# A change to a kernel

A Trainium2 kernel in Tile. Each change is traced through the code before it is run; then its result is given, and at the end why.

## The inputs

From the reference program:

~~~python
D_MODEL = 1024
BATCH = 1
SEQ = 1024
DEPTH = 1
GRID_W = 64
CTX_LEN = 256
HEAD_DIM = 64
A_HEADS = 8
A_KV_HEADS = 2
A_GROUPS = A_HEADS // A_KV_HEADS
B_HEADS = 8
B_KV_HEADS = 2
B_GROUPS = B_HEADS // B_KV_HEADS
WINDOW = 128
BLOCK = 128
ROPE_THETA = 10000.0
D_FF = 2816
CONV_WIDTH = 3
LN_EPS = 1e-5
QK_EPS = 1e-6
N_MOD = 6
DEEPNORM_ALPHA = (2.0 * DEPTH) ** 0.25
DEEPNORM_BETA = (8.0 * DEPTH) ** -0.25
OFF_QA = 0
OFF_KA = OFF_QA + A_HEADS * HEAD_DIM
OFF_VA = OFF_KA + A_KV_HEADS * HEAD_DIM
OFF_QB = OFF_VA + A_KV_HEADS * HEAD_DIM
OFF_KB = OFF_QB + B_HEADS * HEAD_DIM
OFF_VB = OFF_KB + B_KV_HEADS * HEAD_DIM
OFF_GA = OFF_VB + B_KV_HEADS * HEAD_DIM
OFF_GB = OFF_GA + D_MODEL
IN_COLS = OFF_GB + D_MODEL
kernel_name = "hybrid_window_axial_gqa_convffn_dit_layer"
_drawn_inputs = setup_inputs
def setup_inputs(seed: int = 0) -> dict:
    key = jax.random.key(seed)
    ks = jax.random.split(key, 24)
    f32 = jnp.float32
    def normal(k, shape, scale):
        return jax.random.normal(k, shape, f32) * scale
    L = DEPTH
    return {
        "x": normal(ks[0], (BATCH, SEQ, D_MODEL), 1.0),
        "c": normal(ks[1], (BATCH, D_MODEL), 1.0),
        "ctx": normal(ks[2], (BATCH, CTX_LEN, D_MODEL), 1.0),
        "c_ctx": normal(ks[3], (D_MODEL,), 1.0),
        "w_mod": normal(ks[4], (L, D_MODEL, N_MOD * D_MODEL), 0.5 * D_MODEL ** -0.5),
        "b_mod": normal(ks[5], (L, N_MOD * D_MODEL), 0.02),
        "w_in": normal(ks[6], (L, D_MODEL, IN_COLS), D_MODEL ** -0.5),
        "b_in": normal(ks[7], (L, IN_COLS), 0.02),
        "attn_sink": normal(ks[8], (L, A_HEADS), 0.5),
        "q_norm_g": 1.0 + normal(ks[9], (L, HEAD_DIM), 0.05),
        "k_norm_g": 1.0 + normal(ks[10], (L, HEAD_DIM), 0.05),
        "w_branch_a": normal(ks[11], (L, A_HEADS * HEAD_DIM, D_MODEL), (A_HEADS * HEAD_DIM) ** -0.5),
        "w_branch_b": normal(ks[12], (L, B_HEADS * HEAD_DIM, D_MODEL), (B_HEADS * HEAD_DIM) ** -0.5),
        "w_out": normal(ks[13], (L, D_MODEL, D_MODEL), DEEPNORM_BETA * D_MODEL ** -0.5),
        "ln1_g": 1.0 + normal(ks[14], (L, D_MODEL), 0.05),
        "ln1_b": normal(ks[15], (L, D_MODEL), 0.02),
        "w_up": normal(ks[16], (L, D_MODEL, 2 * D_FF), D_MODEL ** -0.5),
        "conv_w": normal(ks[17], (L, CONV_WIDTH, 2 * D_FF), CONV_WIDTH ** -0.5),
        "conv_b": normal(ks[18], (L, 2 * D_FF), 0.02),
        "w_down": normal(ks[19], (L, D_FF, D_MODEL), DEEPNORM_BETA * D_FF ** -0.5),
        "ln2_g": 1.0 + normal(ks[20], (L, D_MODEL), 0.05),
        "ln2_b": normal(ks[21], (L, D_MODEL), 0.02),
    }
def setup_inputs(seed=0):
    import zlib
    import numpy as np
    out = dict(_drawn_inputs(seed))
    spreads = {}
    factors = {'ctx': 8.0,
     'c_ctx': 4.175,
     'b_mod': 6.204,
     'b_in': 8.0,
     'attn_sink': 8.0,
     'q_norm_g': 8.0,
     'k_norm_g': 8.0,
     'w_branch_a': 3.036,
     'ln1_b': 2.857,
     'conv_b': 8.0,
     'ln2_b': 2.756}
    for name, (base, spread) in spreads.items():
        noise = np.random.default_rng([zlib.crc32(name.encode()), seed]).standard_normal(out[name].shape)
        drawn = base * np.exp(spread * noise) if base else spread * noise
        out[name] = jnp.asarray(drawn.astype(out[name].dtype))
    for name, factor in factors.items():
        out[name] = (out[name] * factor).astype(out[name].dtype)
    return out
~~~

## The kernel

This version passes the check below. Parts that the changes do not touch are left out, as marked.

~~~python
from contextlib import ExitStack
import concourse.bass as bass
import concourse.tile as tile
from concourse import mybir
from concourse._compat import with_exitstack
F32 = mybir.dt.float32
R32 = mybir.dt.float32r
AF = mybir.ActivationFunctionType
ALU = mybir.AluOpType
AX = mybir.AxisListType
P = 128
D = 1024
T = 1024
# ... lines 14 to 16 left out
HD = 64
NK = T + NC
FF = 2816
NF = FF // P
# ... lines 21 to 24 left out
HALF = 512
POOL_LO = (3,), (2, 6)
PLAG = 1, 2
VL = 1
NXT = 17
LAG = 3, 3
FILL_END = 26
XPOS = 2
SPAN = 0.8, 0.85
LN1_F = 3500.0, 2000.0, 2000.0
LN1_D = (2500.0, 2000.0, 2000.0, 2500.0), (2500.0, 2000.0, 1000.0, 700.0), (2500.0, 2000.0, 1000.0, 700.0)
LN2_D = 5000.0, 4000.0, 2500.0, 1500.0, 700.0
LN2_E = 3500.0, 3000.0, 1500.0, 800.0, 500.0
NCL = 3
BLD = 2400.0
LN2_S = slice(0, 512), slice(512, 768), slice(768, 1024)
S1 = 0, 1
KVB = 2
GORD = 3, 4, 4, 1, 4
PWB = 5
DAH = 3
D3AT = (7, 5), (7, 9), (4, 1), (4, 4), (4, 7), (4, 10), (5, 2)
NXS = 5
RAWB = 3
OTP = (0, 0),
OTO = (0, 0), (0, 1), (1, 0), (1, 1)
OTK = 4
PSU = 6, 7, 2, 3, 4, 5, 0, 1
PSO = 4, 5, 0, 1, 7, 6, 2, 3
UE = "vector", "vector", "vector", "vector", "vector", "gpsimd", "gpsimd"
LN2_P = 1, 2, 2
GAP = 1
LN1_S = slice(0, 512), slice(512, 768), slice(768, 1024)
VOFF = 0.0
VSPAN = 1.0
VSC = 0, 1
DNS = {u0 + 2 * n + (u0 == 20): (n, j0, j1) for u0, j0, j1 in ((16, 0, 4), (20, 4, 8), (24, 8, 11)) for n in range(3)}
@with_exitstack
def layer_kernel(
    ctx: ExitStack,
    tc: tile.TileContext,
    xT, ctxT, c_row, cc_row, wmodT, bmod, w_kv, w_qa, w_qb, w_g, b_kv, b_qa, b_qb, b_g,
    sink, qg, kg, w_a, w_b, w_out, ln1, ln2, ln2_row, w_up, conv, convb, w_dn,
    rope_c, rope_s, ident_in, mask_in, out,
):
    nc = tc.nc
    PSUM = bass.MemoryType.PSUM
    def split(src, hi, lo, hi_eng, lo_eng):
        if hi_eng is nc.scalar:
            nc.scalar.copy(hi, src)
# ... lines 75 to 78 left out
        lo_eng.tensor_tensor(out=lo, in0=src, in1=hi.bitcast(F32), op=ALU.subtract)
    def mm3(ps, a, b, start, stop, resumed=False):
        nc.tensor.matmul(ps, a[0], b[0], start=start, stop=False, skip_group_check=resumed)
        nc.tensor.matmul(ps, a[0], b[1], start=False, stop=False, skip_group_check=resumed)
        nc.tensor.matmul(ps, a[1], b[0], start=False, stop=stop, skip_group_check=resumed)
# ... lines 84 to 98 left out
    cvt = ctile([P, 8 * NF + 8], F32, "cvt")
    cvw, cvb = cvt[:, 0:6 * NF].rearrange("p (a b) -> p a b", b=3), cvt[:, 6 * NF:8 * NF]
# ... lines 101 to 107 left out
    dpool = ctx.enter_context(tc.tile_pool(name="dpool", bufs=1, space=bass.MemoryType.DRAM))
    NH = NF // 2
    td = [dpool.tile([P, 4, HALF], F32, tag=f"td{j}", name=f"td{j}") for j in range(NH)]
    g2d = [dpool.tile([P, T], F32, tag=f"g2{j}", name=f"g2d{j}") for j in range(NH)]
    zd = [dpool.tile([P, T], F32, tag=f"zd{f}", name=f"zd{f}") for f in range(KT)]
    sgd = [dpool.tile([P, T], F32, tag=f"sg{f}", name=f"sgd{f}") for f in range(2 * KT)]
    hp = tc.alloc_tile_pool(name="hp", bufs=1, side="left", reuse_waits="tile")
    hfree = [(hp, f"H{n}") for n in range(19)]
    hslot = {}
    def ht(name, shape=(P, T), dt=F32):
        hslot[name] = pool, tag = hfree.pop(0)
        return pool.tile(list(shape), dt, tag=tag, name=name, bufs=1)
    def hput(*names):
        for n in names:
            hfree.append(hslot.pop(n))
    qp = tc.alloc_tile_pool(name="qp", bufs=1, side="right", reuse_waits="tile")
    maskr = qp.tile([P, 2, P], R32, tag="mask", name="maskr")
    ph1 = tc.alloc_tile_pool(name="ph1", bufs=1, side="right", reuse_waits="tile")
    ps1 = tc.alloc_tile_pool(name="ps1", bufs=8, space=PSUM, reuse_waits="tile")
    def acc_tile(name, dt=F32):
        return ps1.tile([P, 512], dt, tag="acc", name=name)
    ropet = ht("ropet", (P, 2, NT, HD))
    ropec, ropes = ropet[:, 0], ropet[:, 1]
    gcol = ph1.tile([P, 2, HD], F32, tag="gcol", name="gcol")
    def pw(name, shape=(P, 512), dt=F32):
        return ph1.tile(list(shape), dt, tag="pw", name=name, bufs=PWB)
    def raw(name):
        return ph1.tile([P, 512], F32, tag="raw", name=name, bufs=RAWB)
    def wsplit(wr, nm, le="vector"):
# ... lines 137 to 144 left out
    hTp = tc.alloc_tile_pool(name="hTp", bufs=1, side="right", reuse_waits="tile")
    sc, scc = ht("sc"), ht("scc")
    def spread(dst, src, n):
        row = ht(f"row{n}")
        hput(f"row{n}")
        nc.scalar.dma_start(row, src.partition_broadcast(P))
        nc.scalar.activation(dst, row, AF.Silu)
    def tmp(name):
        t = ht(name)
        hput(name)
# ... lines 155 to 161 left out
    def load1(k):
        wm = []
        for j in (0, 1):
            w = tmp(f"wm{j}_{k}")
            nc.sync.dma_start(w, wmodT[j * 8 + k])
            wm.append(w)
# ... lines 168 to 172 left out
    def modulate(k):
        wm, x, wr = st1.pop(k)
# ... lines 175 to 178 left out
        hh = hTp.tile([P, T], R32, tag="hT", name=f"hh{k}", bufs=16)
        hl = hTp.tile([P, T], R32, tag="hT", name=f"hl{k}", bufs=16)
        a, b = modc[:, k:k + 1], modc[:, 8 + k:9 + k]
        for s in [slice(0, HALF), slice(HALF, T)] if k == 0 else [slice(0, T)]:
            nc.scalar.activation(hh[:, s], x[:, s], AF.Identity, bias=a, scale=b)
            nc.scalar.activation(x[:, s], x[:, s], AF.Identity, bias=a, scale=b)
            nc.vector.tensor_tensor(out=hl[:, s], in0=x[:, s], in1=hh[:, s].bitcast(F32), op=ALU.subtract)
# ... lines 186 to 221 left out
    def rope(eng, dst, src, H, cs, sn, nm, t1=None, t2=None):
# ... lines 223 to 233 left out
    def gfold(dst, gi, t, eng):
        eng.tensor_tensor(out=dst[:, 0], in0=ropec[:, t], in1=gcol[:, gi], op=ALU.mult)
        sv = ropes[:, t].rearrange("p (r a f) -> p r a f", r=2, a=2)
        gv = gcol[:, gi].rearrange("p (r a f) -> p r a f", r=2, a=2)
        dv = dst[:, 1].rearrange("p (r a f) -> p r a f", r=2, a=2)
        for a in (0, 1):
            eng.tensor_tensor(out=dv[:, :, a, :], in0=sv[:, :, a, :], in1=gv[:, :, 1 - a, :], op=ALU.mult)
    def rms_scale(x3, H, nm, sq, ss=None):
        nc.scalar.activation(sq.rearrange("p (h d) -> p h d", d=HD), x3, AF.Square)
        if ss is None:
            ss = ph1.tile([P, 8], F32, tag="ss", name=f"ss{nm}", bufs=4)[:, 0:H]
        nc.vector.tensor_reduce(out=ss, in_=sq.rearrange("p (h d) -> p h d", d=HD), axis=AX.X, op=ALU.add)
        nc.vector.tensor_scalar(out=ss, in0=ss, scalar1=1.0 / HD, scalar2=QK_EPS, op0=ALU.mult, op1=ALU.add)
        nc.gpsimd.tensor_tensor(out=ss, in0=ss, in1=mhalf[:, 0:H], op=ALU.pow)
        return ss
    def rms_apply(x3, H, ss):
        nc.vector.tensor_tensor(out=x3, in0=x3, in1=ss.unsqueeze(2).to_broadcast([P, H, HD]), op=ALU.mult)
    def q_evac(br, t, acc, bias):
        if t % 2 == 0:
            Q[br, t] = ht(f"Q{br}_{t}", (P, 2, 512))
# ... lines 254 to 261 left out
    def qpost(br, t):
        q = qtile(br, t)
        q3 = q.rearrange("p (h d) -> p h d", d=HD)
# ... lines 265 to 269 left out
        def s1():
            st["tb"] = ph1.tile([P, 2, HD], F32, tag="tb", name=f"tbq{t}", bufs=4)
            gfold(st["tb"], 0, t, nc.gpsimd)
            rms_scale(q3, 8, f"q{t}", sqq[0][:, t % 2], pqs[:, t])
            if t == NT - 1:
                sqq.clear()
                hput("sqq")
            nc.gpsimd.tensor_scalar(out=nqs[:, t], in0=pqs[:, t], scalar1=-1.0, scalar2=0.0, op0=ALU.mult, op1=ALU.add)
        def s2():
            tb = st["tb"]
            rope(nc.gpsimd if t % 3 == 2 else nc.vector, q, q, 8, tb[:, 0], tb[:, 1], f"q1_{t}")
        return [s1] + [lambda: None] * GAP + [s2]
    sqq = [ht("sqq", (P, 2, 512))]
# ... lines 283 to 286 left out
    def kv_alloc():
        KL.extend(ht(f"KL{h}", dt=R32) for h in range(4))
        KC.append(ht("KC", (P, 4, NC), R32))
        VT.extend(ht(f"VT{t}", (P, 2, 4, P), R32) for t in range(5))
    bias_kv = bias_tile(b_kv, "bias_kv")
    def kv_post(t, kv):
        st = {}
        kb = kv[:, 128:256].rearrange("p (h d) -> p h d", d=HD)
        def s1():
            vt = VT[t // 2][:, t % 2]
            v3 = kv[:, 256:512].rearrange("p (h d) -> p h d", d=HD)
            nc.scalar.copy(vt[:, :, 0:HD], v3)
# ... lines 299 to 301 left out
            if t < NT:
                st["tb"] = ph1.tile([P, 2, HD], F32, tag="tb", name=f"tbk{t}", bufs=4)
                gfold(st["tb"], 1, t, nc.vector)
                rope(nc.vector, kv[:, 0:128], kv[:, 0:128], 2, ropec[:, t], ropes[:, t], f"ka{t}", tp[0], tp[1])
            nc.gpsimd.tensor_tensor(out=vt[:, :, HD:P], in0=v3, in1=vt[:, :, 0:HD].bitcast(F32), op=ALU.subtract)
        def s2():
            rms_apply(kb, 2, st["ss"])
            tp = st["tp"]
            if t < NT:
                tb = st["tb"]
                rope(nc.vector, kv[:, 128:256], kv[:, 128:256], 2, tb[:, 0], tb[:, 1], f"kb{t}", tp[2], tp[3])
            else:
                nc.gpsimd.tensor_tensor(out=kb, in0=kb, in1=bc(gcol[:, 1], 2), op=ALU.mult)
            st["ks"] = ks = pw(f"ks{t}", (P, 4, P), R32)
            k3 = kv[:, 0:256].rearrange("p (h d) -> p h d", d=HD)
            split(k3, ks[:, :, 0:HD], ks[:, :, HD:P], nc.vector, nc.vector)
        def s3():
            ks = st["ks"]
            tr = acc_tile(f"ktr{t}", R32).rearrange("p (h q) -> p h q", h=4)
            for h in range(4):
                nc.tensor.transpose(tr[:, h], ks[:, h], identr)
            if t < NT:
                for h in range(4):
                    nc.scalar.copy(KL[h][:, t * P:(t + 1) * P], tr[:, h])
            else:
                nc.scalar.copy(KC[0][:, :, (t - NT) * P:(t - NT + 1) * P], tr)
        return [s1] + [lambda: None] * GAP + [s2, s3]
    class Unit:
        def __init__(self, br, i, g):
            self.br, self.i, self.g = br, i, g
            self.id = f"{br}_{i}_{g}"
            if br == 1:
                self.k0, self.w, self.nc_ = 0, T, 2
                self.kt = list(range(10))
# ... lines 336 to 340 left out
        def qprep(self, mk=None):
            nm = self.id
            q3 = qtile(self.br, self.i)[:, self.g * 256:(self.g + 1) * 256].rearrange("p (h d) -> p h d", d=HD)
            qs = qp.tile([P, 4, P], R32, tag="qs", name=f"qs{nm}", bufs=1)
            split(q3, qs[:, :, 0:HD], qs[:, :, HD:P], nc.gpsimd, nc.gpsimd)
            tr = (mk or pt_tile)(f"qtr{nm}", R32)
            for h in range(4):
                nc.tensor.transpose(tr[:, h * P:(h + 1) * P], qs[:, h], identr)
            q1 = qp.tile([P, 512], R32, tag="q1", name=f"q1{nm}", bufs=2)
            q2 = qp.tile([P, 512], R32, tag="q2", name=f"q2{nm}", bufs=2)
            nc.scalar.copy(q1, tr)
            nc.sync.dma_start(q2[0:HD].bitcast(F32), q1[HD:P].bitcast(F32))
            nc.sync.dma_start(q2[HD:P].bitcast(F32), q1[0:HD].bitcast(F32))
            self.q = q1, q2
        def qk(self, o, h, ks, stop=True):
            hs = slice(h * P, (h + 1) * P)
            nc.tensor.matmul(o, self.q[0][:, hs], ks, start=True, stop=False)
            nc.tensor.matmul(o, self.q[1][:, hs], ks, start=False, stop=stop)
        def begin(self):
            self.nm = small(f"nm_{self.id}", (P, 4))
            self.sm = small(f"sm_{self.id}", (P, 4))
            self.other = negsink[:, self.g * 4:self.g * 4 + 4]
        def qscale(self, t):
            return t[:, self.i, self.g * 4:self.g * 4 + 4]
        def soft(self, s, p, h, nm, sm, scale):
            nc.scalar.activation(p, s, AF.Exp, bias=nm[:, h:h + 1], scale=scale, accum_out=sm[:, h:h + 1])
        def lat(self, h):
            kh = self.br * 2 + self.g
            s = None if self.w == 256 and h in S1 else s_tile(f"s{self.id}_{h}")
# ... lines 370 to 395 left out
            hs = slice(h, h + 1)
            p = p_tile(f"p{self.id}_{h}")[:, 0:T if self.br else self.w + NC]
            nc.vector.tensor_scalar(out=p, in0=o, scalar1=self.qscale(nqs)[:, hs] if self.br else -1.0,
                                    scalar2=self.other[:, hs], op0=ALU.mult, op1=ALU.min, accum_out=self.nm[:, hs])
# ... lines 400 to 415 left out
        def norm(self):
            hc = slice(self.g * 4, self.g * 4 + 4)
            f = small(f"f_{self.id}", (P, 4))
            if self.br:
                nc.vector.tensor_tensor(out=f, in0=self.nm, in1=self.other, op=ALU.subtract)
# ... lines 421 to 431 left out
        def rows(self):
# ... lines 433 to 436 left out
            nc.scalar.copy(row, tr[0:4, 0:P])
            dn = dpool.tile([4, P], F32, tag=f"dn{self.id}", name=f"dn{self.id}")
            tokens.append(f"dn{self.id}")
            nc.sync.dma_start(dn, row)
            for a in range(2):
                nc.sync.dma_start(self.rb[a * HD:(a + 1) * HD],
                                  dn.rearrange("(b a) q -> a b q", a=2)[a].partition_broadcast(HD))
# ... lines 444 to 454 left out
        def value_steps(self):
# ... lines 456 to 458 left out
            def tr_step(n):
# ... lines 460 to 465 left out
                if pooled:
                    rw = att.tile([P, 512], F32, tag="ptr", name=f"prw{nm}_{n}", bufs=2)
                    nc.scalar.copy(rw, tr)
                    split(rw, hi, lo, nc.gpsimd, nc.gpsimd)
                else:
                    nc.scalar.copy(hi, tr)
                    nc.vector.tensor_tensor(out=lo, in0=tr, in1=hi.bitcast(F32), op=ALU.subtract)
                parts[n] = hi, lo
                return pooled
            def av_step(n):
# ... lines 476 to 479 left out
                hi, lo = parts.pop(n)
# ... lines 481 to 536 left out
    def prefetch(gi, k):
        if gi == "g":
            hs = []
# ... lines 540 to 545 left out
        nm, src, tiles = groups[gi]
# ... lines 547 to 563 left out
        for _ in range(min(int(total * span[0] / span[1] + 0.01) - n, len(late))):
# ... lines 565 to 571 left out
    def gate(f, hf):
        ps = acc_tile(f"g{f}_{hf}")
# ... lines 574 to 583 left out
        nc.scalar.activation(sg, ps, AF.Sigmoid, bias=bgc[:, f:f + 1])
# ... lines 585 to 612 left out
    for n, (gi, k) in enumerate(order):
# ... lines 614 to 622 left out
        nm, src, tiles = groups[gi]
# ... lines 624 to 636 left out
        if k == KT - 1:
            for t in tiles:
                if gi < 2:
                    kv = ph1.tile([P, 512], F32, tag="kv", name=f"kv{t}", bufs=KVB)
                    nc.vector.tensor_tensor(out=kv, in0=acc[t], in1=bias_kv, op=ALU.add)
                    queue.append(kv_post(t, kv))
                else:
                    q_evac(0, t, acc[t], bias_qa)
                    queue.append(qpost(0, t))
# ... lines 646 to 651 left out
    hput("ropet")
# ... lines 653 to 656 left out
    hTp.release()
    ph1.release()
    ps1.release()
    opool = tc.alloc_tile_pool(name="opool", bufs=1, side="left", reuse_waits="tile")
# ... lines 661 to 666 left out
    att = tc.alloc_tile_pool(name="att", bufs=1, side="right", reuse_waits="tile")
    ps2 = tc.alloc_tile_pool(name="ps2", bufs=1, space=PSUM, reuse_waits="tile")
    def pt_tile(name, dt=F32):
        return ps2.tile([P, 512], dt, tag="pt", name=name, bufs=3)
    def s_tile(name):
        return ps2.tile([P, T], F32, tag="s", name=name, bufs=2)
    def p_tile(name):
        return att.tile([P, T], F32, tag="p", name=name, bufs=8)
    def small(name, shape):
        return att.tile(list(shape), F32, tag=name.split("_")[0], name=name,
# ... lines 677 to 691 left out
    def branch_steps(br, wsrc, halves, wpool, engs, f2s=range(4)):
# ... lines 693 to 701 left out
        def grp(f, hf, mk):
            if (br, f) not in bT:
                bT[br, f] = ht(f"bT{br}_{f}")
# ... lines 705 to 707 left out
            ps = mk(f"b{br}_{f}_{hf}")
            for j in range(4):
                k = (f % 2) * 4 + j
                a = O[br, hf, 0, j // 2][:, j % 2], O[br, hf, 1, j // 2][:, j % 2]
                mm3(ps, (wh[:, k], wl[:, k]), a, j == 0, j == 3)
            nc.vector.tensor_tensor(out=b, in0=ps, in1=b, op=ALU.mult)
        for f2 in f2s:
            steps.append(lambda f2=f2: ld(f2, f"{f2}_{halves[0]}"))
            for f in (2 * f2, 2 * f2 + 1):
                for hf in halves:
                    steps.append(lambda f=f, hf=hf: grp(f, hf, pt_tile))
        return steps
    def done(br, i, g):
        if g and i % 2:
            hput(f"Q{br}_{i - 1}")
        if g and i == NT - 1:
            hput(f"KL{br * 2}", f"KL{br * 2 + 1}")
# ... lines 725 to 727 left out
    for u in range(nu + 1):
        vs = []
        while vq and (vq[0] <= u - VL or vq[0] >= 16 or u >= 17):
            vs += units[vq.pop(0)].value_steps()
        ss = []
        if u < nu:
            ss = units[u].score_steps()
            if u + 2 < nu:
                ss.append(units[u + 2].qprep)
# ... lines 737 to 744 left out
        fs = [fill.pop(0) for _ in range(nf)]
# ... lines 746 to 748 left out
        for lst, of, sp in ((ss, 0.0, SPAN[u >= 17]), (vs, VOFF, VSPAN), (fs, 0.0, 1.0)):
            for n, st_ in enumerate(lst):
                seq.append((of + sp * (n + 0.5) / len(lst), st_))
        for _, st_ in sorted(seq, key=lambda e: e[0]):
# ... lines 753 to 755 left out
        if u < nu:
            vq.append(u)
            done(units[u].br, units[u].i, units[u].g)
    av_issue(True)
    nc.sync.dma_start(cvw, conv)
    nc.sync.dma_start(cvb, convb)
    hput("KC", *[f"VT{t}" for t in range(5)])
    for st_ in first[1:]:
        st_()
    ps2.release()
    att.release()
    qp.release()
    za = tc.alloc_tile_pool(name="za", bufs=1, side="right", reuse_waits="tile")
    wq = tc.alloc_tile_pool(name="wq", bufs=1, side="right", reuse_waits="tile")
    ps3 = tc.alloc_tile_pool(name="ps3", bufs=1, space=PSUM, reuse_waits="tile")
    hfree += [(za, f"Z{n}") for n in range(16)]
    def tm(name, dt=F32, w=T):
        return post.tile([P, w], dt, tag="m", name=name, bufs=4)
    def big(name):
        return ps3.tile([P, T], F32, tag="big", name=name, bufs=3)
    def sml(name, w=512):
        return ps3.tile([P, w], F32, tag="sml", name=name, bufs=2)
    def weight(src, nm, n=8, tag="w", he=None, le=None, rtag="raw"):
        if rtag:
            r = post.tile([P, 8, P], F32, tag=rtag, name=f"r{nm}", bufs=3)[:, 0:n]
        else:
            r = ht(f"r{nm}", (P, n, P))
            hput(f"r{nm}")
        nc.sync.dma_start(r, src)
        if tag is None:
            h, l = (ht(f"{a}{nm}", (P, n, P), R32) for a in "hl")
        else:
            pool = wq if tag == "w" else post
            h, l = (pool.tile([P, 8, P], R32, tag=tag, name=f"{a}{nm}", bufs=4)[:, 0:n] for a in "hl")
# ... lines 790 to 793 left out
    def gemm(ps, w, a, n, halves=(0, 1)):
        for k in range(n):
            for hf in halves:
                s = hsl(hf)
                mm3(ps[:, s], (w[0][:, k], w[1][:, k]), (a[k][0][:, s], a[k][1][:, s]), k == 0, k == n - 1)
# ... lines 799 to 804 left out
    def wout_start(f, rtag="raw"):
        wts[f] = weight(w_out[f], f"wo{f}", 8, tag=None if f < 4 else "wd" if f & 2 else "w", he=nc.scalar,
                        le=nc.vector, rtag=rtag)
        for hf in (0, 1):
            if f < 4:
                zt_[f, hf] = ht(f"z{f}_{hf}", (P, 2, HALF))
# ... lines 811 to 813 left out
    def merge(f):
        m = bT[0, f]
        nc.vector.tensor_tensor(out=m, in0=m, in1=bT[1, f], op=ALU.add)
        mh, ml = ht(f"mh{f}", dt=R32), ht(f"ml{f}", dt=R32)
        split(m, mh, ml, nc.scalar, nc.vector)
        hput(f"bT0_{f}", f"bT1_{f}")
        mrg.append((mh, ml))
# ... lines 821 to 823 left out
    for f in range(2, KT):
        bT[1, f] = ht(f"bT1_{f}")
        nc.sync.dma_start(bT[1, f], sgd[KT + f])
        w = wb[f // 2]
        ps = big(f"b1_{f}")
        for j in range(4):
            k = (f % 2) * 4 + j
            for hf in (0, 1):
                a = O[1, hf, 0, j // 2][:, j % 2], O[1, hf, 1, j // 2][:, j % 2]
                mm3(ps[:, hsl(hf)], (w[0][:, k], w[1][:, k]), a, j == 0, j == 3)
        nc.vector.tensor_tensor(out=bT[1, f], in0=ps, in1=bT[1, f], op=ALU.mult)
# ... lines 835 to 839 left out
    opool.release()
    post = tc.alloc_tile_pool(name="post", bufs=1, side="left", reuse_waits="tile")
# ... lines 842 to 846 left out
    def tiny(name):
        return post.tile([P, 8], F32, tag="tiny", name=name, bufs=6)
    def diag(cols, n, nm):
        dg = tm(f"dg{nm}", w=HALF).rearrange("p (a b) -> p a b", b=P)
# ... lines 851 to 854 left out
    def ln_flush():
        while sqs:
            sqs.pop(0)()
    def ln_add(zf, zs, zq, s, first, nm, qe, se):
        w = s.stop - s.start
        ln_flush()
        if first:
            nc.scalar.activation(zq[:, s], zf, AF.Square)
            nc.gpsimd.tensor_scalar(out=zs[:, s], in0=zf, scalar1=1.0, scalar2=0.0, op0=ALU.mult, op1=ALU.add)
            return
        q = tm(f"sq{nm}", w=w)
        nc.scalar.activation(q, zf, AF.Square)
        se.tensor_tensor(out=zs[:, s], in0=zs[:, s], in1=zf, op=ALU.add)
        sqs.append(lambda: qe.tensor_tensor(out=zq[:, s], in0=zq[:, s], in1=q, op=ALU.add))
    pend = []
    clock = [0.0]
    def tick(n):
        clock[0] += n
        while pend and clock[0] >= pend[0][0]:
            d, fn = pend.pop(0)
            clock[0] -= d
            fn()
        if not pend:
            clock[0] = 0.0
    def drain(keep=0):
        while len(pend) > keep:
            pend.pop(0)[1]()
            clock[0] = 0.0
    def ln_steps(zs, zq, s, nm, emit, first, gap, gap1, gap2, each, pm=2, order=range(KT)):
        w = s.stop - s.start
        n = w // P
        bcs = []
        sv = []
        def stats():
# ... lines 889 to 891 left out
            st = sml(f"st{nm}")
# ... lines 893 to 899 left out
            nc.vector.scalar_tensor_tensor(out=rs[:, 0:n], in0=mv[:, n:2 * n], scalar=LN_EPS, in1=m2[:, 0:n],
                                           op0=ALU.add, op1=ALU.subtract)
            nc.gpsimd.tensor_tensor(out=rs[:, 0:n], in0=rs[:, 0:n], in1=mhalf[:, 0:n], op=ALU.pow)
            nc.vector.tensor_tensor(out=mr[:, 0:n], in0=mv[:, 0:n], in1=rs[:, 0:n], op=ALU.mult)
        def diags():
            bcs.extend(diag(c[:, 0:n], n, f"{a}{nm}") for a, c in zip("rm", sv[2:]))
        def cast():
            both = sml(f"bc{nm}") if 2 * w <= HALF else None
            for i, a in enumerate("rm"):
                ps = sml(f"bc{a}{nm}")[:, 0:w] if both is None else both[:, i * w:(i + 1) * w]
                nc.tensor.matmul(ps, onesf, bcs[i], start=True, stop=True)
                o = post.tile([P, HALF], F32, tag="mrs", name=f"{a}b{nm}", bufs=2)[:, 0:w]
                nc.scalar.copy(o, ps)
                bcs[i] = o
        def apply(f):
            zf = zv(f, s)
            nc.vector.tensor_tensor(out=zf, in0=zf, in1=bcs[0], op=ALU.mult)
            e = nc.vector if (f + 1) % pm else nc.gpsimd
            e.tensor_tensor(out=zf, in0=zf, in1=bcs[1], op=ALU.subtract)
            emit(f, s)
        return [(first, stats), (gap, diags), (gap1, cast)] + [(gap2 if n == 0 else each, lambda f=f: apply(f))
                                                for n, f in enumerate(order)]
    zs, zq = tm("zs1"), tm("zq1")
    def wout_z(f, s, ps, first):
        nc.vector.scalar_tensor_tensor(out=zv(f, s), in0=ps, scalar=modc[:, 16 + f:17 + f], in1=zv(f, s),
                                       op0=ALU.mult, op1=ALU.add)
        ln_add(zv(f, s), zs, zq, s, first, f"a{f}_{s.start}", nc.vector,
               nc.vector if s.start else nc.gpsimd)
    tp = {}
    def affine(o, f, src):
# ... lines 930 to 932 left out
    def sub(e, o, a, b, op=ALU.subtract):
        e.tensor_tensor(out=o, in0=a, in1=b, op=op)
    def emit1(f, s):
# ... lines 936 to 938 left out
        if c.start == 0:
            tp["B", f, hf] = ht(f"B{f}_{hf}", (P, 2, HALF), R32)
        t = tp["B", f, hf]
        z = zv(f, s)
        v = z
        if hf:
            if f < 4 and c.start == 0:
                tp["v", f] = ht(f"v{f}", (P, 2, HALF))
            v = tp["v", f % 4][:, f // 4, c]
            o = z
        else:
            o = ht(f"zo{f}", (P, w))
            hput(f"zo{f}")
# ... lines 952 to 960 left out
        if f >= 4 and s.stop == T:
            hput(f"z{f - 4}_1")
    def build(k):
        (b11, b21), (b12, b22) = [[z[:, a] for a in (0, 1)] for z in (zt_[k, 0], tp["v", k])]
        st = {}
        def parts(a, e):
            for p in "hl":
                tp[a + p, k] = ht(f"T{a}{p}_{k}", (P, 2, HALF), R32)
            nc.scalar.copy(tp[a + "h", k], st[a])
            sub(e, tp[a + "l", k], st[a], tp[a + "h", k].bitcast(F32))
        def s1():
            st["13"] = t = tm(f"t13_{k}").rearrange("p (a q) -> p a q", a=2)
            sub(nc.vector, t[:, 1], b12, b11)
            sub(nc.gpsimd, t[:, 0], b22, b12)
        def s2():
            st["24"] = t = tm(f"t24_{k}").rearrange("p (a q) -> p a q", a=2)
            sub(nc.vector, t[:, 1], b22, st["13"][:, 1])
            sub(nc.gpsimd if k % 2 else nc.vector, t[:, 0], b21, t[:, 1])
            hput(f"z{k}_0", f"v{k}")
        return [s1, s2, lambda: parts("13", nc.vector), lambda: parts("24", nc.vector)]
    def opnd(name, k):
        if name[0] == "B":
            t = tp["B", k + 4 * (name[1] == "2"), int(name[2]) - 1]
# ... lines 984 to 991 left out
    upw = {}
    def ring(name, shape, dt=R32, which=None):
        pool, tag = ((wq, "w"), (post, "wd"))[npair[0] % 2 if which is None else which]
        npair[0] += which is None
        return pool.tile(list(shape), dt, tag=tag, name=name, bufs=4)
    def wring(src, nm, n=8, le=None, which=None):
        r = post.tile([P, 8, P], F32, tag="raw", name=f"r{nm}", bufs=3)[:, 0:n]
# ... lines 999 to 1002 left out
    def up_weights(j, gv, which=None):
        upw[j, gv] = wring(w_up[2 * j + gv], f"wu{gv}_{j}", le=nc.vector, which=which)
    def y_pair(f, s, first=False):
        w = s.stop - s.start
        ps = big(f"y{f}_{s.start}_{w}")
        for a in (0, 1):
            mm_ticked(ps[:, a * HALF:a * HALF + w], wts[f + a], mrg, s)
        for a in (0, 1):
            wout_z(f + a, s, ps[:, a * HALF:a * HALF + w], first and a == 0)
    def ln1(si):
        return ln_steps(zs, zq, LN1_S[si], f"a{si}", emit1, LN1_F[si], *LN1_D[si], order=(0, 4, 1, 5, 2, 6, 3, 7))
    order = ctx.enter_context(ExitStack())
    order.enter_context(tc.manual_schedule(engines={mybir.EngineType.PE}))
# ... lines 1016 to 1020 left out
    pend += ln1(0)
    for f in (0, 2):
        y_pair(f, hsl(1), f == 0)
        hput(*[f"{a}wo{f + n}" for n in (0, 1) for a in "hl"])
    for f in (4, 6):
        for si in (1, 2):
            y_pair(f, LN1_S[si])
            if f == 6:
                pend += ln1(si)
        if f == 4:
            up_weights(0, 0, 0)
            up_weights(0, 1, 0)
    hput(*[f"m{a}{f}" for f in range(KT) for a in "hl"])
    def dsrc(p, k):
        w = w_dn[k], w_dn[NH + k]
        lo, hi = slice(0, 4), slice(4, 8)
        return {1: (w[0][:, lo], td[k][:, 0]), 6: (sd.get((2, k)), td[k][:, 2]),
                2: (w[1][:, lo], g2d[k][:, 0:HALF]), 7: (sd.get((3, k)), td[k][:, 3]),
                4: (w[1][:, hi], td[k][:, 2]), 5: (sd.get((1, k)), td[k][:, 1]),
                3: (sd.get((4, k)), g2d[k][:, HALF:T])}[p]
    def dload(p, k, mk):
# ... lines 1042 to 1044 left out
        pool, tag, bufs = (post, "raw", 3) if n < 3 else (*xs[n - 3], 1)
# ... lines 1046 to 1058 left out
    def dnext():
        if len(dq) < DAH and dseq:
            dq.append(dload(*dseq.pop(0), ring))
    prods = {"A11": "B11", "S2": "T2", "S1": "T1", "S3": "T3", "A12": "B21", "S4": "B22", "A22": "T4"}
    wsrc, wtile, wraw = {}, {}, {}
    ups = {}
    def conv3(t, u, c):
        nc.scalar.activation(t, u, AF.Identity, bias=cvb[:, c:c + 1], scale=cvw[:, c, 1:2])
        nc.vector.scalar_tensor_tensor(out=t[:, 1:T], in0=u[:, 0:T - 1], scalar=cvw[:, c, 0:1], in1=t[:, 1:T],
                                       op0=ALU.mult, op1=ALU.add)
        nc.vector.scalar_tensor_tensor(out=t[:, 0:T - 1], in0=u[:, 1:T], scalar=cvw[:, c, 2:3],
                                       in1=t[:, 0:T - 1], op0=ALU.mult, op1=ALU.add)
    def twice(a, n=2):
        return a.unsqueeze(1).to_broadcast([P, n, HALF])
    def gated(j, tg, tv):
        lo, hi = tg[:, 0:HALF], tg[:, HALF:T]
        if j < NH:
            nc.vector.tensor_tensor(out=tg, in0=tg, in1=tv, op=ALU.mult)
            nc.vector.tensor_tensor(out=tv[:, 0:HALF], in0=lo, in1=hi, op=ALU.add)
            nc.sync.dma_start(td[j][:, 0], lo)
            nc.sync.dma_start(td[j][:, 3], hi)
            nc.sync.dma_start(td[j][:, 1:3], twice(tv[:, 0:HALF]))
        else:
            nc.vector.scalar_tensor_tensor(out=tg, in0=tg, scalar=-1.0, in1=tv, op0=ALU.mult, op1=ALU.mult)
            nc.sync.dma_start(g2d[j - NH], tg)
            nc.gpsimd.dma_start(td[j - NH][:, 2:4], twice(hi), accum_op=ALU.add)
    def up_start(j, gv):
        if (j, gv) not in ups:
            if (j, gv) not in upw:
                up_weights(j, gv)
            ups[j, gv] = big(f"u{gv}_{j}"), upw.pop((j, gv)), set()
        return ups[j, gv]
    def up_mm(j, gv, slices):
        ps, w, done = up_start(j, gv)
        for s in slices:
            if s.start in done:
                continue
            done.add(s.start)
            hf = s.start // HALF
            c = slice(s.start - hf * HALF, s.stop - hf * HALF)
            for k in range(KT):
                t = tp["B", k, hf]
                mm3(ps[:, s], (w[0][:, k], w[1][:, k]), (t[:, 0, c], t[:, 1, c]), k == 0, k == KT - 1)
                tick((s.stop - s.start) / 0.8)
    def up_conv(j):
        cv = []
        for gv in (0, 1):
            up_mm(j, gv, [hsl(0), hsl(1)])
            if gv == 0:
                hslot[f"c0_{j}"] = pool, tag = cs[j % 2]
                t = pool.tile([P, T], F32, tag=tag, name=f"c0_{j}", bufs=1)
            else:
                t = ht(f"c1_{j}")
            conv3(t, ups.pop((j, gv))[0], gv * NF + j)
            cv.append(t)
        nc.scalar.activation(cv[0], cv[0], AF.Silu)
        gated(j, *cv)
        hput(f"c1_{j}")
    up_weights(1, 0, 1)
    up_weights(1, 1, 1)
    for j, gv in ((0, 0), (0, 1), (1, 0)):
        up_start(j, gv)
    for si, s in enumerate(LN1_S):
        drain((len(LN1_S) - 1 - si) * (KT + 3))
        for j, gv in ((0, 0), (0, 1), (1, 0)):
            up_mm(j, gv, [s])
            if s.stop == T:
                ups[j, gv][2].add(HALF)
    cs = [hfree.pop(0) for _ in range(2)]
    for k in range(4):
        pend += [(BLD, fn) for fn in build(k)]
    for j in range(NCL):
        up_conv(j)
    drain()
    hput(*[f"B{k}_1" for k in range(4)])
    ps3.release()
    ps3 = tc.alloc_tile_pool(name="ps3u", bufs=1, space=PSUM, reuse_waits="tile")
    ubanks = list(PSU)
    def bank(name):
        n = ubanks.pop(0)
        ubanks.append(n)
        return ps3.tile([P, HALF], F32, tag=f"u{n}", name=name)
    for n in range(8):
        ps3.tile([P, HALF], F32, tag=f"u{n}", name=f"u{n}")
    def wload(j):
        wraw[j] = [post.tile([P, 8, P], F32, tag="raw", name=f"ru{gv}_{j}", bufs=3) for gv in (0, 1)]
        for gv in (0, 1):
            nc.sync.dma_start(wraw[j][gv], w_up[2 * j + gv])
        (a11, a12), (_, a22) = [[r[:, 4 * n:4 * n + 4].rearrange("p a b -> p (a b)") for n in (0, 1)]
                                for r in wraw[j]]
        wsrc[j, "A11"], wsrc[j, "A12"], wsrc[j, "A22"] = a11, a12, a22
    def wsums(j, mk):
        (a11, a12), (a21, a22) = [[r[:, 4 * n:4 * n + 4].rearrange("p a b -> p (a b)") for n in (0, 1)]
                                  for r in wraw.pop(j)]
        s12, s34 = (mk(f"s{a}_{j}").rearrange("p (a b) -> p a b", a=2) for a in ("12", "34"))
        for o, a, b, op in ((s12[:, 0], a21, a22, ALU.add), (s12[:, 1], s12[:, 0], a11, ALU.subtract),
                            (s34[:, 0], a11, a21, ALU.subtract), (s34[:, 1], a12, s12[:, 1], ALU.subtract)):
            sub(nc.gpsimd, o, a, b, op)
        wsrc.update({(j, "S1"): s12[:, 0], (j, "S2"): s12[:, 1], (j, "S3"): s34[:, 0], (j, "S4"): s34[:, 1]})
    def pairs(j, *names):
        for n in names:
            if (j, n) not in wsrc:
                continue
            pool, tag = ((wq, "w"), (post, "wd"))[npair[0] % 2]
            npair[0] += 1
            t = wtile[j, n] = pool.tile([P, 2, HALF], R32, tag=tag, name=f"w{n}_{j}", bufs=4)
            split(wsrc.pop((j, n)), t[:, 0], t[:, 1], nc.scalar, getattr(nc, UE[list(prods).index(n)]))
    def prod(j, n, o, start, stop):
        w = wtile.pop((j, n))
        for k in range(4):
            c = slice(k * P, (k + 1) * P)
            mm3(o, (w[:, 0, c], w[:, 1, c]), opnd(prods[n], k), start and k == 0, stop and k == 3, not start)
            tick(HALF / 0.8)
    def add(o, p, q, e=nc.vector):
        e.tensor_tensor(out=o, in0=p, in1=q, op=ALU.add)
    lohalf, hihalf = slice(0, HALF), slice(HALF, T)
    def up_tile(j):
        a, b, c, d = (bank(f"{n}{j}") for n in "abcd")
        pv = ht(f"pv{j}", (P, 2, HALF))
        pe, ve = pv[:, 0], pv[:, 1]
        ug, uv, tv = (ht(f"{n}{j}") for n in ("ug", "uv", "tv"))
        pool, tag = cs[j % 2]
        tg = pool.tile([P, T], F32, tag=tag, name=f"tg{j}", bufs=1)
        prod(j, "A11", a, True, True)
        nc.scalar.copy(pe, a)
        prod(j, "S2", b, True, True)
        add(ve, b, pe)
        prod(j, "S1", c, True, True)
        nc.scalar.copy(uv[:, hihalf], c)
        pairs(j, "A12", "S4", "A22")
        if j + 1 < NF:
            wload(j + 1)
            wsums(j + 1, tm)
        prod(j, "S3", d, True, True)
        add(uv[:, hihalf], d, uv[:, hihalf])
        add(uv[:, hihalf], uv[:, hihalf], ve, nc.gpsimd)
        pairs(j + 1, "A11")
        prod(j, "A12", a, False, True)
        nc.scalar.copy(ug[:, lohalf], a)
        prod(j, "S4", c, False, True)
        add(ug[:, hihalf], c, ve)
        conv3(tg, ug, j)
        nc.scalar.activation(tg, tg, AF.Silu)
        pairs(j + 1, "S2", "S1", "S3")
        prod(j, "A22", d, False, True)
        add(uv[:, lohalf], d, ve)
        conv3(tv, uv, NF + j)
        gated(j, tg, tv)
        hput(*[f"{n}{j}" for n in ("pv", "ug", "uv", "tv")])
    wload(NCL)
    wsums(NCL, tm)
    pairs(NCL, "A11", "S2", "S1", "S3")
    for j in range(NCL, NF):
        if j == NF - 1:
            dnext()
        up_tile(j)
    hput(*[f"B{f}_0" for f in range(KT)], *[f"B{f}_1" for f in range(4, KT)],
         *[f"T{a}_{k}" for k in range(4) for a in ("13h", "13l", "24h", "24l")])
    hfree += cs
    def emit2(f, s):
        w = s.stop - s.start
        t = ht(f"of{f}_{s.start}", (P, w))
        hput(f"of{f}_{s.start}")
# ... lines 1222 to 1228 left out
    def accum_affine(f, s, src, neg):
        t = tm(f"ya{f}", w=HALF)
# ... lines 1231 to 1233 left out
    ps3.release()
    ps4 = tc.alloc_tile_pool(name="ps4", bufs=1, space=PSUM, reuse_waits="tile")
    banks = list(PSO)
    def sml(name, w=512):
        n = banks.pop(0)
        banks.append(n)
# ... lines 1240 to 1244 left out
    d3, evict, after = [], [], []
    h0, h1 = hsl(0), hsl(1)
    def product(p):
# ... lines 1248 to 1250 left out
        for k in range(NH):
            dnext()
            dnext()
            if (p, k) in D3AT:
                d3.append(dload(3, len(d3), ht))
            if evict and (k % 2 or p == 5):
                evict.pop(0)()
            if not evict and after:
                after.pop()()
            h, l = dq.pop(0)
# ... lines 1261 to 1265 left out
    nmod = post.tile([P, 8], F32, tag="nmod", name="nmod")
    nc.vector.tensor_scalar(out=nmod, in0=modc[:, 40:48], scalar1=-1.0, scalar2=None, op0=ALU.mult)
    hfree[:] = hfree[7:] + hfree[:7]
    xs += [hfree.pop(0) for _ in range(NXS)]
    lnr = ht("lnr", (P, 2, HALF)), ht("lnr2", (P, 2, HALF))
    for k in range(4):
        for hf in (0, 1):
            zt_[k, hf] = ht(f"zz{k}_{hf}", (P, 2, HALF))
    u2 = [ht(f"u2{n}", (P, 2, HALF)) for n in (0, 1)]
    u2 = [u2[f // 2][:, f % 2] for f in range(4)]
    u3 = [ht(f"u3{n}", (P, 2, HALF)) for n in (0, 1)]
    u3 = [u3[f // 2][:, f % 2] for f in range(4)]
    zs2, zq2 = tm("zs2"), tm("zq2")
# ... lines 1279 to 1281 left out
    for p in (1, 6, 2, 7, 4, 5):
# ... lines 1283 to 1292 left out
        def ev(f, o, p=p):
            if p == 1:
                nc.scalar.copy(u2[f], o)
            elif p == 6:
                accum(f, h0, u2[f], False)
                nc.vector.tensor_tensor(out=u2[f], in0=u2[f], in1=o, op=ALU.subtract)
# ... lines 1299 to 1302 left out
            elif p == 7:
# ... lines 1304 to 1306 left out
                if f == 3:
                    hput("u20", "u21", "u30", "u31")
# ... lines 1309 to 1315 left out
        if p == 4:
            after.append(lambda: pend.extend(ln_steps(zs2, zq2, h0, "b0", emit2, *LN2_D, LN2_P[0])))
# ... lines 1318 to 1320 left out
    hfree += xs
# ... lines 1322 to 1330 left out
    pr = [ht(f"pr{n}", (P, 4, w)) for n in range(4)]
# ... lines 1332 to 1335 left out
    zero4 = post.tile([P, 8], F32, tag="zero4", name="zero4")
# ... lines 1337 to 1393 left out
    drain(OTK)
# ... lines 1395 to 1410 left out
    drain()
# ... lines 1412 to 1417 left out
def _arrange(i):
# ... lines 1419 to 1447 left out
    cs = np.concatenate([np.cos(ar), np.cos(ar), np.cos(ac), np.cos(ac)], 1).astype(np.float32)
# ... lines 1449 to 1510 left out
~~~

## The check

Each version is built for the chip and then run in the instruction-level simulator with its race detector on. The run must end, and the outputs must be finite and agree with the reference within bounds. A version can fail by a data race, a semaphore race, a deadlock, NaN or inf, wrong values, a read of memory that it has not written, or a refusal by the build. The simulator fills memory that was never written with NaN and refuses most reads of bytes that still belong to an earlier tile. Tile gives a tile its slot at its first write; tiles of one tag take their slots in the order in which the code first writes them, while other ready work may be reordered; a deadlock over slots is found when the kernel is built. The race detector takes semaphore waits and drains, with what follows from them, as order. Queue order serves between TensorE's matmuls and transposes, except in the row-tile case below; on another engine it does not order a compute instruction's write after an earlier compute instruction's read, whatever the distance. It also counts as data races, when nothing orders them, two engines on one PSUM bank and 32-partition quadrant, reads included; two matmuls from different row tiles of one tiling mode into one bank and quadrant; and two Pool instructions in which different Q7 cores both read or both write the same 16 partitions, the cores being counted from each operand's start partition. A wait on an engine's compute instruction covers its earlier compute instructions. Most reads of SBUF or PSUM bytes last written under another tensor's name are refused, padding included.

## Change 1, to the kernel above

~~~diff
--- before.py
+++ after.py
@@ -354,7 +354,8 @@
             self.q = q1, q2
         def qk(self, o, h, ks, stop=True):
             hs = slice(h * P, (h + 1) * P)
-            nc.tensor.matmul(o, self.q[0][:, hs], ks, start=True, stop=False)
+            nc.tensor.matmul(o, self.q[0][0:HD, hs], ks[0:HD], start=True, stop=False)
+            nc.tensor.matmul(o, self.q[0][HD:P, hs], ks[HD:P], start=False, stop=False)
             nc.tensor.matmul(o, self.q[1][:, hs], ks, start=False, stop=stop)
         def begin(self):
             self.nm = small(f"nm_{self.id}", (P, 4))
~~~

### Trace

1. The single hunk, in `Unit.qk`: the matmul `self.q[0][:, hs]` × `ks` with K=128 becomes two matmuls with K=64. The first uses partitions 0:64 with `start=True`, the second partitions 64:128 with `start=False`. Both write the same PSUM output `o`. The `self.q[1]` matmul is unchanged. Touched: `q1` (pool `qp`, tag `q1`, [128, 512] R32), the key operand `ks`, and `o`. No new tile, tag or semaphore.

2. What do the operands hold? `split(q3, qs[:, :, 0:HD], qs[:, :, HD:P], ...)` puts hi in columns 0:64 and lo in columns 64:128. After `nc.tensor.transpose(tr[:, h * P:(h + 1) * P], qs[:, h], identr)` and `nc.scalar.copy(q1, tr)`, `q1` has qhi on partitions 0:64 and qlo on 64:128. The two DMAs into `q2` swap the halves. Keys follow the same layout through `split(k3, ks[:, :, 0:HD], ks[:, :, HD:P], ...)` and the copies into `KL[h]` and `KC[0]`. All 128 partitions of `q1` are written by one copy under the name `q1{nm}`, so the new slices read nothing unwritten.

3. Is the arithmetic kept? The old first matmul gives the sum over partitions 0..127 of q1·k, which is qhi·khi + qlo·klo. The new pair gives qhi·khi from partitions 0..63, then adds qlo·klo from 64..127. The `q2` matmul adds qlo·khi + qhi·klo. The terms are the same up to fp32 summation order.

4. Are the accumulation flags right? The first matmul has `start=True`, clears the written-bits of the bank on the quadrants it writes, and sets them on its columns. M is the free size of the stationary operand, `hs` = 128 columns, so all four quadrants are written. The second matmul, `start=False`, finds the bits set on the same columns and adds. The group still has one start and one stop, and taken in sequence it gives the right sum.

5. Are the operands legal? For h=0, `hs` = 0:128; for h=1, 128:256; for h=3, 384:512, within the 512 columns of `q1`. First matmul: stationary [64, 128] and moving [64, N], both starting at partition 0. Second: both start at partition 64. The Trainium skill, page "TensorE: Matmul & The Clock Gate", states that the row of the tile position follows the start partition of the SBUF operands and must be 0, 32, 64 or 96. Here 0 and 64 qualify, and the two operands agree in each instruction. The callers of `qk` are in lines left out. `ks[0:HD]` slices dim 0, the partition dimension that the old matmul contracted over with 128 entries. On a float32r matmul at K=64 from row 64, the Trainium skill does not say; the printed lines show no ground for a refusal.

6. Neighbours on TensorE. For the first unit, h=0, the queue holds M1 (rows 0:64, tile position (0,0), size 64×128), M2 (rows 64:128, tile position (64,0), size 64×128), and M3 (full 128×128). M1 and M2 share a tiling mode and sit in different row tiles. Both write `o`, so they hit the same bank, the same columns and quadrants 0 to 3. The pair repeats in every call of `qk`, for h=0..3 in the first, middle and last units alike.

7. Does anything order M2 after M1? The TensorE page states that matmuls start and end in program order, but also that matmuls in distinct row groups run concurrently, starting a few nanoseconds apart. The Trainium skill, page "PSUM — Partial Sum Buffer", states that different row tiles may not access one bank at the same time, and that software must synchronise them. It reports error 1004 from four columns up, and silently wrong sums below that. Tile gives two TensorE instructions queue order only, and that order does not suffice across row tiles of one tiling mode that write one PSUM bank and quadrant. M1 and M2 are adjacent lines on one tile `o`. No wait, drain or instruction of another engine lies between them. Their inputs `q1` and `ks` are the same tiles, so no separate data wait for M2 depends on M1's completion. The check names exactly this pair as a data race.

8. Remaining places. M2 to M3 changes tiling mode, which falls outside the rule for row tiles of one mode. No instruction is removed, so no wait is lost. Pool sizes and slot order are unchanged, which excludes a space refusal or a slot deadlock.

9. Forecast. Values, flags and written bytes hold. The unordered pair M1/M2 into one bank and quadrant is certain on every schedule and arises at the first `qk` call. A build refusal of the tiled float32r form would come earlier but has no support in the printed lines. The expected first failure is a data race, as a PSUM bank conflict between row tiles.

Verdict before the run: it fails with a data race (chance of passing: 6 in 100).

### Result

The version failed with a data race.

~~~text
PsumBankConflict: PSUM bank conflict (core 0): PE WRITE(s0_0_0_0_3028) and the earlier PE WRITE(s0_0_0_0_3028) both use PSUM bank 0, partitions 0-31, and nothing orders them: the earlier instruction is PE instruction #1441 and engine PE is only synchronized with PE instructions through #1356. PSUM collision: two Tensor Engine matmuls from different row tiles (stationary operands at SBUF partitions 0 and 64, tiling mode 64x128) write the same PSUM bank quadrant (partitions 0-127 and 0-127) without ordering. The PE array runs different row tiles of one tiling mode concurrently; on trn2 this is NRT error 1004 (PSUM_COLLISION) at 4 or more fp32 columns per matmul and silently wrong sums at 1-2 columns.
Prior Instruction I-3029 :  PE Matmult wait:S[Activation_49]>=187 out=[dt.float32@s0_0_0_0_3028_set:[[512, 128], [1, 256]]] in=[dt.float32r@KL0_2095_set:[[1024, 64], [1, 256]], dt.float32r@q10_0_0_2448_set:[[512, 64], [1, 128]]] start_tensor_calc=True stop_tensor_calc=False tile_size=(64, 128) tile_position=(0, 0) 
Current Instruction I-3030 :  PE Matmult out=[dt.float32@s0_0_0_0_3028_set:[[512, 128], [1, 256]]] in=[dt.float32r@KL0_2095_set+65536:[[1024, 64], [1, 256]], dt.float32r@q10_0_0_2448_set+32768:[[512, 64], [1, 128]]] start_tensor_calc=False stop_tensor_calc=False tile_size=(64, 128) tile_position=(64, 0) 
~~~

## Trying a fix

Step 7 found this fault. I-3029 and I-3030 are its M1 and M2: 64x128 tiles at rows 0 and 64, both into `s0_0_0_0_3028`, bank 0, with PE synchronized only through #1356. The repair keeps the K=64 hi·hi product and omits lo·lo, as `mm3` does, so no row-64 write remains.

~~~diff
--- before.py
+++ after.py
@@ -356,5 +356,4 @@
             hs = slice(h * P, (h + 1) * P)
             nc.tensor.matmul(o, self.q[0][0:HD, hs], ks[0:HD], start=True, stop=False)
-            nc.tensor.matmul(o, self.q[0][HD:P, hs], ks[HD:P], start=False, stop=False)
             nc.tensor.matmul(o, self.q[1][:, hs], ks, start=False, stop=stop)
         def begin(self):
~~~

The K=64 matmuls in `qk` then all use the row tile at 0, within a call and between calls; the `q2` matmul is full-height, so queue order serves. Start flags, columns and tiles stay the same. The new risk is numerical: qlo·klo is lost from each score, and `q_norm_g` and `k_norm_g` are scaled by 8. It is a product of two rounding remainders, so the bounds should hold. A 64-row tile elsewhere in left-out lines is a smaller risk. Chance of passing: 88 in 100.

The patched version passed the check.

The pass confirms that with every K=64 matmul of `qk` in the row tile at 0, queue order satisfies the check, and that the bounds tolerate scores without qlo·klo. It does not measure that term's size, and the patched version was not run on a chip. The patch cures the race without added order, but gives up the second half of the split: the lo·lo product is no longer computed.

## Why change 1 failed

The Trainium skill, page "PSUM — Partial Sum Buffer", decides the case: different row tiles may not access one PSUM bank at the same time, and software must synchronise them. Before the change both matmuls of `qk` spanned all 128 rows, so no second row tile existed and queue order served.

A chip would be harmed: that page reports error 1004 from four fp32 columns per matmul, and this pair has 256 (not run on a chip).

The trace in hindsight. The forecast was right. Step 7 decided it, on the tile positions that step 6 derived. Its wrong sums below four columns go slightly beyond the message, which gives them for 1-2 columns.

The result settles the open doubt of steps 5 and 9: the build accepted a float32r matmul at K=64 from partition 64. It also confirms step 7's claim that no wait lies between the two. Step 5 left the callers' key operand open, and the message shows 64 partitions and 256 columns of it.

On step 8, the patched version passes with a 64-row matmul at row 0 followed by the full `self.q[1]` matmul, so that change of tiling mode is accepted by the check; the change from row 64 to the full array was not run to the end. The sums of steps 3 and 4 with the lo·lo term in its own matmul stay untested, since the patched version omits that term.

To carry over. When a change splits a matmul along the contraction into partition slices with different start partitions, check whether the pieces write the same PSUM bank and quadrant. If they are different row tiles of one tiling mode, TensorE queue order does not separate them, even inside one accumulation group. The same holds for any two such matmuls, split from one or not: they need a wait or an explicit drain between them, or a change that takes them out of the rule, such as separate PSUM banks or one row tile.
